# A change to a kernel

A Trainium2 kernel in Tile. Each change is traced through the code before it is run; then its result is given, and at the end why.

## The inputs

From the reference program:

~~~python
D_MODEL = 4096
BATCH = 1
SEQ = 256
DEPTH = 1
H_A = 16
QK_NOPE = 128
QK_ROPE = 64
QK_DIM_A = QK_NOPE + QK_ROPE
V_DIM_A = 128
Q_LORA = 1024
KV_LORA = 512
ROPE_THETA = 10000.0
H_B = 16
HEAD_DIM_B = 128
IDX_HEADS = 32
IDX_DIM = 64
TOPK_MAX = 256
N_BUCKETS = 32
MAX_DISTANCE = 128
Q_BLOCK = 128
EPS = 1e-6
WIDTH_A = H_A * V_DIM_A
WIDTH_B = H_B * HEAD_DIM_B
COL_SIZES = [
    Q_LORA,
    KV_LORA,
    QK_ROPE,
    H_B * HEAD_DIM_B,
    HEAD_DIM_B,
    HEAD_DIM_B,
    IDX_HEADS * IDX_DIM,
    IDX_DIM,
    IDX_HEADS,
    WIDTH_A,
    WIDTH_B,
    D_MODEL,
    D_MODEL,
]
IN_COLS = int(sum(COL_SIZES))
SPLIT_POINTS = [int(v) for v in np.cumsum(COL_SIZES)[:-1]]
kernel_name = "hybrid_mla_dsa_gated_merge"
_drawn_inputs = setup_inputs
def setup_inputs(seed: int = 0) -> dict:
    key = jax.random.key(seed)
    ks = jax.random.split(key, 20)
    f32 = jnp.float32
    nrm = lambda k, shape, fan: jax.random.normal(k, shape, f32) * (fan ** -0.5)
    gain = lambda k, n: 1.0 + 0.05 * jax.random.normal(k, (n,), f32)
    x = jax.random.normal(ks[0], (BATCH, SEQ, D_MODEL), f32)
    offset = jax.random.randint(ks[1], (BATCH, 1), 0, 1024, dtype=jnp.int32)
    positions = offset + jnp.arange(SEQ, dtype=jnp.int32)[None, :]
    return {
        "x": x,
        "positions": positions,
        "g_pre": gain(ks[2], D_MODEL),
        "w_in": nrm(ks[3], (D_MODEL, IN_COLS), D_MODEL),
        "g_q_lat": gain(ks[4], Q_LORA),
        "g_kv_lat": gain(ks[5], KV_LORA),
        "w_uq": nrm(ks[6], (Q_LORA, H_A * QK_DIM_A), Q_LORA),
        "w_ukv": nrm(ks[7], (KV_LORA, H_A * (QK_NOPE + V_DIM_A)), KV_LORA),
        "g_qn_a": gain(ks[8], QK_DIM_A),
        "g_kn_a": gain(ks[9], QK_DIM_A),
        "g_qn_b": gain(ks[10], HEAD_DIM_B),
        "g_kn_b": gain(ks[11], HEAD_DIM_B),
        "t5_bias": 0.5 * jax.random.normal(ks[12], (N_BUCKETS, H_B), f32),
        "p_a": nrm(ks[13], (WIDTH_A, D_MODEL), WIDTH_A),
        "p_b": nrm(ks[14], (WIDTH_B, D_MODEL), WIDTH_B),
        "w_o": nrm(ks[15], (D_MODEL, D_MODEL), D_MODEL),
    }
def setup_inputs(seed=0):
    import zlib
    import numpy as np
    out = dict(_drawn_inputs(seed))
    spreads = {}
    factors = {'g_pre': 3.266,
     'g_q_lat': 8.0,
     'g_kv_lat': 8.0,
     'g_qn_a': 8.0,
     'g_kn_a': 8.0,
     'g_qn_b': 8.0,
     'g_kn_b': 8.0,
     't5_bias': 3.109}
    for name, (base, spread) in spreads.items():
        noise = np.random.default_rng([zlib.crc32(name.encode()), seed]).standard_normal(out[name].shape)
        drawn = base * np.exp(spread * noise) if base else spread * noise
        out[name] = __import__('jax').numpy.asarray(drawn.astype(out[name].dtype))
    for name, factor in factors.items():
        out[name] = (out[name] * factor).astype(out[name].dtype)
    return out
~~~

## The kernel

This version passes the check below. Parts that the changes do not touch are left out, as marked.

~~~python
from collections import deque
from contextlib import ExitStack
import concourse.bass as bass
import concourse.tile as tile
from concourse import mybir
from concourse._compat import with_exitstack
from concourse.masks import make_identity
F32 = mybir.dt.float32
F32R = mybir.dt.float32r
BF16 = mybir.dt.bfloat16
I32 = mybir.dt.int32
AF = mybir.ActivationFunctionType
# ... lines 13 to 15 left out
P = 128
S = 256
# ... lines 18 to 29 left out
C_GA, C_GB, C_MA, C_MB = 6048, 8096, 10144, 14240
# ... lines 31 to 35 left out
PACKING = {"w_in": (NARROW, WIDE), "w_uq": ([[(384 * j, 384)] for j in range(8)], []),
           "w_ukv": ([[(512 * j, 512)] for j in range(8)], []),
           "p_a": ([], WHOLE), "p_b": ([], WHOLE), "w_o": ([], WHOLE)}
def packed(name, w):
    import numpy as np
    narrow, wide = PACKING[name]
    parts = []
    for segs in narrow:
        a = [w[:, c0:c0 + wd] for c0, wd in segs]
# ... lines 45 to 50 left out
        parts.append(out.reshape(-1))
    for c0 in wide:
        parts.append(w[:, c0:c0 + 1024].reshape(-1, 2, P, 1024)[:, ::-1].transpose(0, 2, 1, 3).reshape(-1))
    return parts
class Packed:
    def __init__(self, ap, name, rows):
        self.ap, self.at = ap, {}
        narrow, wide = PACKING[name]
        o = 0
        for segs in narrow + [[(c0, 1024)] for c0 in wide]:
            n = sum(wd for _, wd in segs)
            self.at[segs[0][0]] = o, n
            o += rows * n
    def rows(self, c0, pair):
        o, n = self.at[c0]
        o += pair * P * 2 * n
        return self.ap[o:o + P * 2 * n].rearrange("(p c) -> p c", p=P)
@with_exitstack
def kernel_body(ctx: ExitStack, tc: tile.TileContext, x, positions, g_pre, w_in, g_q_lat,
                               g_kv_lat, w_uq, w_ukv, g_qn_a, g_kn_a, g_qn_b, g_kn_b, t5_bias, p_a, p_b,
# ... lines 71 to 73 left out
    of = out[0]
    w_in, w_uq, w_ukv, p_a, p_b, w_o = (
        Packed(w, name, rows) for w, name, rows in (
            (w_in, "w_in", D), (w_uq, "w_uq", 1024), (w_ukv, "w_ukv", 512), (p_a, "p_a", 2048), (p_b, "p_b", 2048),
# ... lines 78 to 81 left out
    cp.tile([P, (-(nc.sbuf_base + 2 * 32 + P * 4) % 512) // 4], F32, name="fill")
    big = ctx.enter_context(tc.tile_pool(name="big", bufs=1))
    rp = ctx.enter_context(tc.tile_pool(name="fill2", bufs=1, side="right"))
    rp.tile([P, 120], F32, name="fill2")
    st_stack = ExitStack()
    st = st_stack.enter_context(tc.tile_pool(name="stream", bufs=1, side="right"))
    wk_stack = ExitStack()
    cq = wk_stack.enter_context(tc.tile_pool(name="consts2", bufs=1))
# ... lines 90 to 101 stand in the diff
        def __init__(self, eng, fixed, rate):
            self.eng, self.fixed, self.rate, self.credit = eng, fixed, rate, 0.0
        def __getattr__(self, name):
            fn = getattr(self.eng, name)
            def call(*args, **kw):
                out = args[0] if args else kw["out"]
                size = out
                if name in ("tensor_reduce",):
# ... lines 110 to 118 left out
    def copy_scaled(dst, src, scale=None):
        if scale is None:
            act.copy(dst, src)
        else:
            act.activation(dst, src, AF.Copy, scale=scale)
    def split(hi, lo, src, g=None):
        copy_scaled(hi, src, g)
        if g is None:
            dve.tensor_tensor(lo, src, hi.bitcast(F32), op=ALU.subtract)
        else:
            dve.scalar_tensor_tensor(lo, src, g, hi.bitcast(F32), op0=ALU.mult, op1=ALU.subtract)
    def mm3(o, ah, al, bh, bl, start, stop):
        nc.tensor.matmul(o, ah, bh, start=start, stop=False)
        nc.tensor.matmul(o, al, bh, start=False, stop=False)
        nc.tensor.matmul(o, ah, bl, start=False, stop=stop)
    def split_stacked(t, src):
        for e in range(2):
            own, other = slice(64 * e, 64 * e + 64), slice(64 - 64 * e, 128 - 64 * e)
            act.copy(t[e][own], src[own])
            dve.tensor_tensor(t[e][other], src[own], t[e][own].bitcast(F32), op=ALU.subtract)
    def flat(t):
        return t.rearrange("p a t -> p (a t)")
# ... lines 141 to 151 left out
    held = {"acc": 0, "nat": 0}
    LIMIT = {"nat": 3, "s": 2, "pth": 2, "qth": 2, "o": 2, "sq": 1, "mts": 2}
    def acquire(what):
        while held.get(what, 0) >= LIMIT[what]:
            yield
        held[what] = held.get(what, 0) + 1
# ... lines 158 to 160 left out
    def spawn(gen, ready=None, lane="prep", space=1):
        pending.append((gen, ready, lane, space))
# ... lines 163 to 168 left out
    def tick(share=(1.4, 1.6)):
        clock["t"] += 1
        for p in list(pending) if not clock["stalled"] else ():
            gen, ready, lane, space = p
            if clock["t"] >= lanes.get(lane, 0) and (ready is None or ready()):
                pending.remove(p)
                active.append(gen)
# ... lines 176 to 188 left out
    def idle():
        while len(active) > 1 or pending:
            yield
    def drain():
        while active or pending:
# ... lines 194 to 203 left out
    def run_streams():
# ... lines 205 to 207 left out
        def dma(i):
# ... lines 209 to 211 left out
            raw = st.tile([P, 1024], F32, name="raw", bufs=4)
            raws[i] = raw[:, :2 * width(i)].rearrange("p (k c) -> p k c", k=2)
            n2 = 2 * sum(s[1] for s in segs)
            src = w.rows(segs[0][0], u)
            for a in (slice(0, n2 // 2), slice(n2 // 2, n2)) if i == 0 else (slice(0, n2),):
                nc.sync.dma_start(raw[:, a], src[:, a])
# ... lines 218 to 221 left out
        def hi_part(i):
# ... lines 223 to 225 left out
            for ks in k_parts(i):
                nc.scalar.copy(t[:, ks, :width(i)], raws[i][:, ks, :])
        def lo_part(i):
# ... lines 229 to 232 left out
            for ks in k_parts(i):
                nc.vector.tensor_tensor(t[:, ks, :wd], raws[i][:, ks, :], his[i][:, ks, :wd].bitcast(F32),
                                        op=ALU.subtract)
# ... lines 236 to 251 left out
        nc.scalar.copy(h0[:, 1, :], raws[0][:, 1, :])
        for kk in range(2):
            nc.vector.tensor_tensor(l0[:, kk, :], raws[0][:, kk, :], h0[:, kk, :].bitcast(F32), op=ALU.subtract)
# ... lines 255 to 263 left out
        for i, (spec, u) in enumerate(units):
            stat, w, segs, done, pre, each = spec
            if u == 0:
                if pre is not None:
                    pre()
                while held["acc"] >= 2:
# ... lines 270 to 283 left out
            for kk in range(2):
                k = 2 * u + kk
                xh, xl = stat[1](k)
                if i == 0:
                    for m in range(2):
                        ms = slice(m * P, (m + 1) * P)
                        nc.tensor.matmul(accm[m][:, :wd], xh[:, ms], his[0][:, kk, :wd], start=k == 0, stop=False)
                        nc.tensor.matmul(accm[m][:, :wd], xl[:, ms], his[0][:, kk, :wd], start=False, stop=False)
# ... lines 292 to 295 left out
                    for m in range(2):
                        ms = slice(m * P, (m + 1) * P)
                        nc.tensor.matmul(accm[m][:, :wd], xh[:, ms], los[0][:, kk, :wd], start=False, stop=False)
                else:
                    for m in range(2):
                        ms = slice(m * P, (m + 1) * P)
                        mm3(accm[m][:, :wd], xh[:, ms], xl[:, ms], his[i][:, kk, :wd], los[i][:, kk, :wd],
                            k == 0, k == nk - 1)
                if kk == 0:
                    if each is not None:
# ... lines 306 to 312 left out
    busy_bank = ps_at.tile([P, 2, S], F32, name="at")
    def keep_busy(n):
        for _ in range(n):
            nc.tensor.matmul(flat(busy_bank), zeros[:, :P], zeros, start=True, stop=True)
# ... lines 317 to 324 left out
    def rsqrt_mean(dst, ssum, n, n_el):
        dve.tensor_scalar(dst, ssum, 1.0 / n, EPS, op0=ALU.mult, op1=ALU.add)
# ... lines 327 to 337 left out
    G_PRE, G_Q, G_KV, G_QB, G_KB, G_QA, G_KA = 0, 32, 40, 44, 45, 46, 47
# ... lines 339 to 348 left out
    bp = b_stack.enter_context(tc.tile_pool(name="bpool", bufs=1))
# ... lines 350 to 357 left out
    def split_blocks(hi, lo, k0, tr, g0, between=None):
        if between is not None:
            between()
        for a in range(2):
            copy_scaled(hi[:, k0 + a, :], tr[:, a * S:(a + 1) * S], gcol(g0 + a))
        for a in range(2):
            dve.scalar_tensor_tensor(lo[:, k0 + a, :], tr[:, a * S:(a + 1) * S], gcol(g0 + a),
                                     hi[:, k0 + a, :].bitcast(F32), op0=ALU.mult, op1=ALU.subtract)
    xth, xtl = [], []
    for c in range(8):
        xth.append(big.tile([P, 4, S], F32R, name=f"h{c}"))
        xtl.append(big.tile([P, 4, S], F32R, name=f"l{c}"))
    stat_x = (KT, lambda k: (xth[k // 4][:, k % 4, :], xtl[k // 4][:, k % 4, :]))
    xnat = {}
    def x_dma(c, part=None):
        if c >= 8:
            return
        if c not in xnat:
            xnat[c] = flat(nat_tile())
        k0, k1 = (0, 4) if part is None else (2 * part, 2 * part + 2)
        nc.sync.dma_start(xnat[c][:, S * k0:S * k1], flat(xt[:, 4 * c + k0:4 * c + k1, :]))
# ... lines 379 to 383 left out
    def x_square(c):
        if c >= 8:
            return
        sq = xsum if c == 0 else flat(wk.tile([P, 2, 512], F32, name="sq"))
        act.activation(sq, xnat[c], AF.Square)
        if c > 0:
            dve.tensor_tensor(xsum, xsum, sq, op=ALU.add)
# ... lines 391 to 412 left out
    def each_first(u):
# ... lines 414 to 417 left out
        elif u > 0:
# ... lines 419 to 421 left out
    def x_dma_consts():
        dve.memset(cst_sb, 0.0)
        nc.gpsimd.dma_start(cst_sb, cst)
        nc.gpsimd.dma_start(flat(grot), grots)
# ... lines 426 to 430 left out
        def later():
# ... lines 432 to 437 left out
        spawn(later())
# ... lines 439 to 446 left out
    def row_scale():
        ssr = bp.tile([P, 2], F32, name="ssr")
        dve.tensor_tensor(xsum[:, 0:512], xsum[:, 0:512], xsum[:, 512:1024], op=ALU.add)
        dve.tensor_tensor(xred, xsum[:, 0:S], xsum[:, S:2 * S], op=ALU.add)
# ... lines 451 to 544 left out
    def t5():
# ... lines 546 to 548 left out
        part = bp.tile([P, 16], BF16, name="part")
# ... lines 550 to 600 left out
    def index_head(cell, j, sp, a, e):
# ... lines 602 to 604 left out
        lg = ps_at.tile([P, 2, S], F32, name="at")
# ... lines 606 to 615 left out
        for m in range(2):
            dve.scalar_tensor_tensor(score[:, m, :], rl[:, m, :], wix[:, m, h:h + 1], score[:, m, :],
                                     op0=ALU.mult, op1=ALU.add)
# ... lines 619 to 637 left out
    def topk():
# ... lines 639 to 646 left out
        dve.tensor_tensor(score, score, cm, op=ALU.add)
        for h4 in range(4):
            for m in range(2):
                yield
                dst = bias[:, m, h4 * 4:(h4 + 1) * 4, :]
                dve.tensor_tensor(dst, dst, score[:, m, None, :].to_broadcast([P, 4, S]), op=ALU.add)
            state["masked"] = h4
    def softmax_pv(s, nmx, sign, vh, vl, o_dst):
        sm = wk.tile([P, 2], F32, name="sm", bufs=4)
        for m in range(2):
            act.activation(s[:, m, :], s[:, m, :], AF.Exp, bias=nmx[:, m:m + 1], scale=sign,
# ... lines 658 to 667 left out
        split(flat(ph), flat(pl), transpose4(lambda sc, m: s[:, m, sc * P:(sc + 1) * P]))
# ... lines 669 to 671 left out
        pv = ps_at.tile([P, 2, S], F32, name="at")
# ... lines 673 to 675 left out
        act.copy(o_dst, pv[:, 0, :])
# ... lines 677 to 682 left out
    def b_prep(qn, cell, j):
# ... lines 684 to 687 left out
        dve.tensor_reduce(rq, sq.rearrange("p m (h d) -> p m h d", d=P), axis=AX.X, op=ALU.add)
# ... lines 689 to 692 left out
        for hp in range(2):
            yield from acquire("qth")
            qh, ql = q_pair_tiles()
            split(flat(qh), flat(ql), transpose4(lambda a, m: qn[:, m, (hp * 2 + a) * P:(hp * 2 + a + 1) * P]),
# ... lines 697 to 704 left out
    def b_head(cell, j, hh):
# ... lines 706 to 711 left out
        lg = ps_at.tile([P, 2, S], F32, name="at")
# ... lines 713 to 718 left out
        for m in range(2):
            dve.scalar_tensor_tensor(s[:, m, :], lg[:, m, :], cell["rq"][:, m, hh:hh + 1], bias[:, m, h, :],
                                           op0=ALU.mult, op1=ALU.add)
# ... lines 722 to 742 left out
    def gate(br, j, now=True):
        c0 = (C_GA if br == "a" else C_GB) + 512 * j
        def post(sg):
            gos = []
            for hp in range(2):
# ... lines 748 to 750 left out
                gos.append(go)
# ... lines 752 to 769 left out
        def done(acc):
            sg = yield from get_nat()
            act.credit -= 2.6
            for m in range(2):
                act.activation(sg[:, m, :], acc[:, m, :], AF.Silu, scale=r[:, m:m + 1])
# ... lines 775 to 777 left out
        return stream(stat_x, w_in, [(c0, 512)], done, now=now)
# ... lines 779 to 790 left out
    def latent(cn, i, dsth, dstl, k0, g0):
# ... lines 792 to 797 left out
        for kp in range(2):
            tr = transpose4(lambda a, m: cn[:, m, (kp * 2 + a) * P:(kp * 2 + a + 1) * P])
            split_blocks(dsth, dstl, k0 + kp * 2, tr, g0 + kp * 2)
            yield
        release("nat")
        if i == 1:
            dve.tensor_tensor(A["r2"], A["ssl"][:, :, 0], A["ssl"][:, :, 1], op=ALU.add)
# ... lines 805 to 807 left out
    def done_latent(i):
        def done(acc):
# ... lines 810 to 813 left out
            hs, ls, k0, g0 = (("cqh", "cql", 0, G_Q), ("cqh", "cql", 4, G_Q + 4), ("ckh", "ckl", 0, G_KV))[i]
            spawn(latent(cn, i, A[hs], A[ls], k0, g0))
# ... lines 816 to 822 left out
    def a_q(qn, cell):
# ... lines 824 to 830 left out
        split(flat(qh), flat(ql), transpose4(lambda a, m: q4[:, m, a, 0:P]), gcol(G_QA))
# ... lines 832 to 836 left out
        dve.tensor_reduce(rq, sq[:, :, :384].rearrange("p m (h d) -> p m h d", d=192), axis=AX.X, op=ALU.add)
# ... lines 838 to 850 left out
    def a_k(kn, cell, pr):
# ... lines 852 to 859 left out
        dve.tensor_reduce(rk, sq4, axis=AX.X, op=ALU.add)
        release("sq")
        dve.tensor_tensor(rk, rk, sskr[:, :, None].to_broadcast([P, 2, 2]), op=ALU.add)
# ... lines 863 to 866 left out
        split(vh, vl, kv4[:, :, :, P:])
# ... lines 868 to 879 left out
        while pr > 1 and ("a", 2 * pr - 3) not in started:
# ... lines 881 to 883 left out
        split(flat(kth), flat(ktl), transpose4(lambda a, m: knn[:, m, a, :]), gcol(G_KA))
# ... lines 885 to 887 left out
        split(flat(krh), flat(krl), transpose4(lambda a, m: krp[:, m, a].rearrange("p r d -> p (r d)")))
        cell["k"] = (kth, ktl, krh, krl)
        cell["v"] = (vh, vl)
    def a_head(cell, pr, a):
# ... lines 892 to 899 left out
        lg = ps_at.tile([P, 2, S], F32, name="at")
# ... lines 901 to 907 left out
        started.add(("a", 2 * pr + a))
        s = f32_tile()
        nmx = wk.tile([P, 2], F32, name="nmx", bufs=4)
        for m in range(2):
            dve.tensor_tensor_reduce(out=s[:, m, :], in0=lg[:, m, :], in1=cm[:, m, :],
                                     scale=cell["rq"][:, m, a:a + 1], scalar=3.0e38, op0=ALU.add, op1=ALU.min,
# ... lines 914 to 940 left out
    started = set()
    def merge_gate(b):
        return stream(stat_x, w_in, [(C_MA + 512 * b, 512)], done_ma(b), each=each_pack if b else None, now=False)
    def plan_attention():
        q0, k0 = pair(0)
        plan.extend(q0 + k0)
        for n, cuts in enumerate((((1, 0, 3), (2, 5, 8), (3, 10, 13)), ((4, 0, 3), (5, 5, 8), (6, 10, 13)), ((7, 0, 3),), ())):
# ... lines 948 to 956 left out
    F = {"h": xth, "l": xtl, "blocks": 0}
# ... lines 958 to 960 left out
    QUARTERS = [(m, h) for m in range(2) for h in range(2)]
    wide_stack = ExitStack()
    def open_wide():
        A["stack"].close()
        wk_stack.close()
        F["px"] = ctx.enter_context(tc.tile_pool(name="sumpool", bufs=1))
        F["pa"] = ctx.enter_context(tc.tile_pool(name="wide", bufs=1))
    def split_w(hi, lo, src):
# ... lines 969 to 975 stand in the diff
        ps = (4 * g, 4 * g + 2) if g < 4 else EXTRA
        if g < 4:
            hl = [F["px"].tile([P, len(ps), 3, P], F32R, name=f"{q}{g}") for q in ("xh", "xl")]
        else:
            t = more_tile()
            hl = [t[:, 0], t[:, 1]]
        for i, p in enumerate(ps):
            SUMS[p] = flat(hl[0][:, i]), flat(hl[1][:, i])
        return hl
    def a_sums(sums, a):
        v = nc.vector.tensor_tensor
        a11, a21, a12, a22 = (a[:, :, q, :] for q in range(4))
        s1, s2, s4 = (sums[:, :, q, :] for q in range(3))
        v(s1, a21, a22, op=ALU.add)
        v(a21, a21, a11, op=ALU.subtract)
        v(s2, s1, a11, op=ALU.subtract)
        v(s4, a12, s2, op=ALU.subtract)
    def pair_of(q, p):
        return flat(F[q][p // 2][:, 2 * (p % 2):2 * (p % 2) + 2, :])
    def pack(ps, t, tiles=None, now=True):
# ... lines 996 to 999 left out
        for i in range(n):
            nc.vector.tensor_tensor(t[:, 512 * i:512 * i + 512], hl["h"][i].bitcast(F32), hl["l"][i].bitcast(F32),
                                    op=ALU.add)
        a_sums(sums, a)
        xh, xl = tiles or sum_tiles(ps[0] // 4)
        def rest():
            for i in range(n):
                nc.scalar.copy(hl["h"][i][:, P:2 * P], a[:, i, 1, :])
            nc.scalar.copy(xh, sums)
            for i in range(n):
                nc.vector.tensor_tensor(hl["l"][i][:, P:2 * P], a[:, i, 1, :], hl["h"][i][:, P:2 * P].bitcast(F32),
                                        op=ALU.subtract)
            nc.vector.tensor_tensor(xl, sums, xh.bitcast(F32), op=ALU.subtract)
        if not now:
            return rest
        rest()
    def wraw():
        return F["pa"].tile([P, 4, 512], F32, name="wraw", bufs=3)
    def out_sig(d, sg, b):
        nc.gpsimd.dma_start(sig_d[d][:, 512 * b:512 * b + 512].rearrange("(m p) c -> p m c", p=P), sg)
    def done_ma(b):
        def done(acc):
# ... lines 1022 to 1025 left out
            for m in range(2):
                nc.scalar.activation(sg[:, m, :], acc[:, m, :], AF.Sigmoid, scale=r[:, m:m + 1])
# ... lines 1028 to 1037 left out
    def each_pack(u):
        for rest in F.pop("rests", ()):
            rest()
        cc = PACKS.get(u // 2 if u % 2 == 0 else 8 + u // 2)
        if cc is not None:
            F["rests"] = [pack((4 * cc, 4 * cc + 2), flat(wraw()), now=False)]
    plan_attention()
    sched = []
    def block(w, c0, order, end, base=0, fourth=False, last=False):
# ... lines 1047 to 1057 stand in the diff
            tr = [bank() for _ in range(2)]
            at = [flat(ps_at.tile([P, 2, S], F32, name="at")) for _ in range(2)]
            return [tr[0], tr[1], at[0], at[1]]
        t = [ps_acc.tile([P, 2, 512], F32, name="acc") for _ in range(2)]
        return [t[0][:, 0], t[0][:, 1], t[1][:, 0], t[1][:, 1]]
    def banks_c(b):
        if b["c"] is None:
            b["c"] = dict(zip(QUARTERS, bank_set(b["sets"][0])))
        return b["c"]
    def banks_s(b):
        if b["s"] is None:
            b["s"] = dict(zip(("p1", "p7", "p5", "p6"), bank_set(b["sets"][1])))
        return b["s"]
# ... lines 1071 to 1077 stand in the diff
        kind, p, b = u["kind"], u["p"], u["b"]
        F["nraw"] = (F.get("nraw", 0) + 1) % 4
        if F["nraw"] == 0 and b["fourth"]:
            t = spare()[:, 0:2048].rearrange("p (q c) -> p q c", q=4)
        else:
            t = wraw()
        raws[i] = t
        nc.sync.dma_start(flat(t), b["w"].rows(b["c0"], p))
    def new_a(c):
        F["h"][c] = big.tile([P, 4, S], F32R, name=f"h{c}")
        F["l"][c] = big.tile([P, 4, S], F32R, name=f"l{c}")
        return F["h"][c], F["l"][c]
    def tail_set():
# ... lines 1091 to 1118 stand in the diff
    def split_parts(parts):
        for hi, _, src in parts:
            nc.scalar.copy(hi, src)
        for hi, lo, src in parts:
            nc.vector.tensor_tensor(lo, src, hi.bitcast(F32), op=ALU.subtract)
    def pack_raw(sums, raw):
        a_sums(sums.rearrange("p (c q t) -> p c q t", c=1, q=3), raw.rearrange("p (c q t) -> p c q t", c=1, q=4))
    landed = {}
    def spare():
        if "spare" not in F:
            F["spare"], F["half"] = F["pa"].tile([P, 3072], F32, name="spare"), 0
        return F["spare"]
    def spare_half():
        h = F["half"] = 1 - F["half"]
        x, s = ((0, 1024), (2048, 1536))[h]
        return spare()[:, x:x + 1024], spare()[:, s:s + 384]
    def load_chunk(c, heads):
        x, sums = landed[c] = spare_half()
        if heads:
            nc.gpsimd.dma_start(x, flat(go_d[c // 4][:, 4 * (c % 4):4 * (c % 4) + 4, :]))
            return
        nc.gpsimd.dma_start(x, flat(mt_d[:, 4 * c:4 * c + 4, :]))
        nc.gpsimd.dma_start(sums, flat(ms_d[:, c]))
    def make_chunk(c, heads):
        x, sums = landed.pop(c)
        h, l = new_a(c)
        parts = [(flat(h), flat(l), x)]
        ps = [p for p in (2 * c, 2 * c + 1) if not heads or p in PACKED_HEADS][:1]
        for p in ps:
            if p not in F["sums"]:
                sum_tiles(p // 4)
                F["sums"] = (4 * (p // 4), 4 * (p // 4) + 2)
            if heads:
                pack_raw(sums, x[:, 512 * (p - 2 * c):512 * (p - 2 * c) + 512])
            parts.append(SUMS[p] + (sums,))
        split_parts(parts)
    def load_extra():
        landed["e"] = spare_half()[0][:, 0:384 * len(EXTRA)]
        nc.gpsimd.dma_start(landed["e"], ms_d[:, 8:8 + len(EXTRA)].rearrange("p c q t -> p (c q t)"))
# ... lines 1158 to 1170 stand in the diff
            return
# ... lines 1172 to 1180 stand in the diff
                if "extra" not in F:
                    F["extra"] = sum_tiles(4)
                i = EXTRA.index(p)
                F["rest"] = pack((p,), flat(wsum()), [t[:, i:i + 1] for t in F["extra"]], now=False)
            else:
                if not F.get("late"):
                    xh, xl = sum_tiles(3)
                    F["late"] = [(xh[:, i:i + 1], xl[:, i:i + 1]) for i in range(2)]
                F["rest"] = pack((p,), flat(wsum()), F["late"].pop(0), now=False)
            return
        if kind == "d":
            raw = flat(misc())
            xh, xl = sum_tiles(3)
            F["late"] = [(xh[:, 1:2], xl[:, 1:2])]
            w = flat(wsum())[:, 0:384]
            pack_raw(w, raw[:, 0:512])
            parts = []
            for q in (1, 0):
                h, l = new_a(6 + q)
                parts.append((flat(h), flat(l), raw[:, 1024 * q:1024 * q + 1024]))
            parts.append(SUMS[12] + (w,))
            split_parts(parts)
            return
        raw = raws[i]
# ... lines 1205 to 1220 stand in the diff
        if kind == "p":
# ... lines 1222 to 1235 stand in the diff
        mm3(o, ah, al, bh, bl, new, stop)
    def unit_q(i, u):
        b = u["b"]
        cb = banks_c(b)
        for low in range(2):
            for kk in (1, 0):
                k = 2 * (b["base"] + u["p"]) + kk
                for m, h in QUARTERS:
                    a = [F[q][k // 4][:, k % 4, m * P:(m + 1) * P] for q in "hl"]
                    o = cb[m, h]
                    if low:
                        nc.tensor.matmul(o, a[0], los[i][:, 2 * (1 - kk) + h, :], start=False, stop=False)
                        continue
                    for x in a:
                        nc.tensor.matmul(o, x, his[i][:, 2 * (1 - kk) + h, :], start=id(o) not in b["on"], stop=False)
                        b["on"].add(id(o))
    def unit_s(i, u):
        b = u["b"]
        p = b["base"] + u["p"]
# ... lines 1255 to 1272 stand in the diff
        for m, h in quarters:
            for kk in range(2):
                k = 2 * (b["base"] + u["p"]) + kk
                ah, al = F["h"][k // 4][:, k % 4, m * P:(m + 1) * P], F["l"][k // 4][:, k % 4, m * P:(m + 1) * P]
                product(b, cb[m, h], ah, al, his[i][:, 2 * (1 - kk) + h, :], los[i][:, 2 * (1 - kk) + h, :], u["last"] and kk == 1)
            if after is not None:
                after(m, h)
    def ev_tiles():
        return [F["pb"].tile([P, 512], F32, name=f"ev{i}") for i in range(4)]
    def sums_early(b):
        e = b["ev"] = dict(zip(QUARTERS, quarter_tiles() if b["w"] is p_b else ev_tiles()))
        s = b["s"]
        v = nc.vector.tensor_tensor
        nc.scalar.copy(e[0, 0], s["p1"])
        v(e[0, 1], s["p6"], e[0, 0], op=ALU.add)
        v(e[1, 0], s["p7"], e[0, 1], op=ALU.add)
        v(e[0, 1], s["p5"], e[0, 1], op=ALU.add)
        v(e[1, 1], s["p5"], e[1, 0], op=ALU.add)
    def sum_late(b, m, h, cs=slice(0, 512)):
        e = b["ev"][m, h]
# ... lines 1293 to 1301 stand in the diff
            def finish(m):
                for h in range(2):
# ... lines 1304 to 1313 stand in the diff
    def end_gb(b):
        def silu(m):
            for h in range(2):
                e = b["ev"][m, h]
                nc.scalar.activation(e, e, AF.Silu, scale=r[:, m:m + 1])
        F["gate"] = b["ev"]
        for h in range(2):
            sum_late(b, 1, h)
        later.append((1, lambda: silu(1)))
        later.append((2, lambda: silu(0)))
    values = {}
    def load_value(c):
        values[c] = spare_half()[0]
        o = oa_d[:, 4 * c:4 * c + 4, :] if c < 2 else ob_d[:, 4 * c - 8:4 * c - 4, :]
        nc.gpsimd.dma_start(values[c], flat(o))
    def transpose_gate(g, sets):
        e = F["gate"]
        banks = transpose_block(e, sets)
        for j2, q in enumerate(QUARTERS):
            nc.scalar.copy(e[q], banks[j2])
        def finish():
            for j2, q in enumerate(QUARTERS):
                t = values[2 * g + j2 // 2][:, 512 * (j2 % 2):512 * (j2 % 2) + 512]
                nc.vector.tensor_tensor(t, t, e[q], op=ALU.mult)
            for c in (2 * g, 2 * g + 1):
# ... lines 1339 to 1359 stand in the diff
        for m in range(2):
            nc.gpsimd.dma_start(flat(misc()[:, 2 * m:2 * m + 2, :]),
                                sig_d[d][m * P:(m + 1) * P, 1024 * cb:1024 * cb + 1024])
    def times_sig(e, m):
        for h in range(2):
            nc.vector.tensor_tensor(e[m, h], e[m, h], misc()[:, 2 * m + h, :], op=ALU.mult)
    def end_pa(b):
        def finish(m):
            times_sig(b["ev"], m)
            if m == 1:
                load_sig(1, b["c0"] // 1024)
        F["merged"] = b["ev"]
        later.append((2, lambda: join(b, 1)))
        later.append((3, lambda: finish(0)))
        later.append((5, lambda: finish(1)))
    def end_pb(b):
        def finish():
            for m in range(2):
                times_sig(b["ev"], m)
                for h in range(2):
                    a = F["merged"][m, h]
                    nc.vector.tensor_tensor(a, a, b["ev"][m, h], op=ALU.add)
        for q in QUARTERS:
            sum_late(b, *q)
        later.append((1, finish))
    def transpose_merged(cb, sets):
        banks = transpose_block(F["merged"], sets)
        for j2 in range(4):
            nc.scalar.copy(misc()[:, j2, :], banks[j2])
        if cb < 3:
            later.append((1, lambda: keep_merged(cb)))
    def transpose_block(e, sets):
        banks = bank_set(sets[1])
# ... lines 1393 to 1399 left out
    def keep_merged(cb):
        t = flat(misc())
        a = t.rearrange("p (c q t) -> p c q t", c=2, q=8)
        todo = [(2 * cb, F["px"].tile([P, 2, 3, P], F32R, name="xh2"), a[:, :, 0:4])]
        if cb == 0:
            todo.append((8, F["px"].tile([P, 2, 3, P], F32R, name="xl2"), a[:, :, 4:8]))
# ... lines 1406 to 1409 left out
        nc.gpsimd.dma_start(flat(mt_d[:, 8 * cb:8 * cb + 8, :]), t)
    for cb in range(4):
        oa = f"p0 p1 p2 t{cb - 1} p3 s4 p5 s6 p7".split()
        ob = "p0 p1 p2 p3 s4 p5 s6 p7".split()
        if cb == 0:
            oa = "L2 p0 g1 L3 p1 g2 L4 p2 p3 g3 L5 s4 g4 L6 p5 s6 g5 L7 p7".split()
            ob = "p0 g6 p1 g7 p2 p3 s4 p5 s6 p7".split()
        elif cb == 3:
            oa = "p0 p1 p2 t2 l0 p3 s4 m0 l1 p5 s6 m1 l2 p7".split()
            ob = "l3 p0 m2 l4 p1 p2 m3 l5 p3 s4 m4 p5 s6 m5 p7".split()
        block(p_a, 1024 * cb, oa, end_pa)
        block(p_b, 1024 * cb, ob, end_pb, base=8)
    def at_out(ap, c0, m, h):
        return ap[m * P:(m + 1) * P, c0 + 512 * h:c0 + 512 * h + 512]
    def add_x(b, m, h):
        nc.gpsimd.dma_start(b["ev"][m, h], at_out(xf, b["c0"], m, h), accum_op=ALU.add)
    def end_out(b):
        def finish():
            for q in QUARTERS:
# ... lines 1429 to 1444 stand in the diff
        if b["w"] is p_a and u["at"] == 6:
            load_sig(0, b["c0"] // 1024)
    def run_wide():
# ... lines 1448 to 1454 stand in the diff
            if b is not None:
                on_unit(u)
                while first:
                    first.pop(0)()
                upto = next((j for j in units if j > i and sum(i < k <= j for k in units) == 2), len(sched) - 1)
                while done < upto:
                    done += 1
                    prep(done)
                for j in [j for j in loads if j > done][:3 + (b is not None and b["fourth"])]:
                    raw_dma(j)
                for n, f in list(later):
                    later.remove((n, f))
                    if n > 1:
                        later.append((n - 1, f))
                    else:
                        f()
            if u["kind"] == "t":
                transpose_merged(u["p"], u["sets"])
            elif u["kind"] == "b":
                load_value(u["p"])
            elif u["kind"] == "T":
                transpose_gate(u["p"], u["sets"])
            elif u["kind"] in "Ll":
                load_chunk(u["p"], u["kind"] == "L")
            elif u["kind"] in "gm":
                make_chunk(u["p"], u["kind"] == "g")
            elif u["kind"] == "e":
# ... lines 1482 to 1488 stand in the diff
                        nc.sync.dma_start(F["x"][:, j, :], at_out(xf, b["c0"], m, h))
                unit_s(i, u)
                if u["last_s"]:
                    sums_early(b)
                    if b["end"] is None:
                        for j, q in enumerate(QUARTERS):
                            nc.vector.tensor_tensor(b["ev"][q], b["ev"][q], F["x"][:, j, :], op=ALU.add)
            elif u["kind"] == "p" and u["last"] and b["end"] is None:
                def after(m, h):
                    for q in range(2) if (m, h) == (1, 1) else (None,):
                        cs = slice(0, 512) if q is None else slice(256 * q, 256 * q + 256)
                        sum_late(b, m, h, cs)
# ... lines 1501 to 1507 stand in the diff
                unit_q(i, u)
            if b is not None and u["last"] and b["end"] is not None:
                b["end"](b)
            for d in (raws, tops, los, hits, lots):
                d.pop(i, None)
    def pre(*fs):
        def go():
# ... lines 1515 to 1526 left out
def _constants():
# ... lines 1528 to 1530 left out
    for b in range(N_BUCKETS):
        if b == 0:
            thr[b] = -1.0e9
        elif b < half:
# ... lines 1535 to 1542 left out
_INS = ["x", "positions", "g_pre", "w_in", "g_q_lat", "g_kv_lat", "w_uq", "w_ukv", "g_qn_a", "g_kn_a",
        "g_qn_b", "g_kn_b", "t5_bias", "p_a", "p_b", "w_o"]
def _layouts(x, positions, g_pre, g_q_lat, g_kv_lat, g_qn_a, g_kn_a, g_qn_b, g_kn_b, t5_bias):
# ... lines 1546 to 1550 left out
    posn = np.concatenate([np.broadcast_to(pos, (P, S)), pos.reshape(2, P).T,
                           np.repeat(pos.reshape(4, 64), 32, axis=0)], axis=1)
    shifted = np.concatenate([np.zeros_like(t5_bias[:1]), t5_bias[:-1]])
    return [("xt", x[0].reshape(S, KT, P).transpose(2, 1, 0)), ("gcols", np.concatenate(cols).T),
            ("grots", np.broadcast_to(rots, (P, 128))), ("posn", posn),
            ("t5n", np.concatenate([np.tile(t5_bias, (4, 1)), np.tile(shifted, (4, 1))], axis=1))]
def kernel(**inputs):
# ... lines 1558 to 1569 left out
    for name, a in feeds:
        arrays[f"in_{name}"] = a
        args.append(nc.dram_tensor(f"in_{name}", a.shape, _mybir.dt.from_np(a.dtype), kind="ExternalInput").ap())
    o = nc.dram_tensor("out_0", (1, S, D), F32, kind="ExternalOutput").ap()
# ... lines 1574 to 1577 left out
~~~

## The check

Each version is built for the chip and then run in the instruction-level simulator with its race detector on. The run must end, and the outputs must be finite and agree with the reference within bounds. A version can fail by a data race, a semaphore race, a deadlock, NaN or inf, wrong values, a read of memory that it has not written, or a refusal by the build. The simulator fills memory that was never written with NaN and refuses most reads of bytes that still belong to an earlier tile. Tile gives a tile its slot at its first write; tiles of one tag take their slots in the order in which the code first writes them, while other ready work may be reordered; a deadlock over slots is found when the kernel is built. The race detector takes semaphore waits and drains, with what follows from them, as order. Queue order serves between TensorE's matmuls and transposes, except in the row-tile case below; on another engine it does not order a compute instruction's write after an earlier compute instruction's read, whatever the distance. It also counts as data races, when nothing orders them, two engines on one PSUM bank and 32-partition quadrant, reads included; two matmuls from different row tiles of one tiling mode into one bank and quadrant; and two Pool instructions in which different Q7 cores both read or both write the same 16 partitions, the cores being counted from each operand's start partition. A wait on an engine's compute instruction covers its earlier compute instructions. Most reads of SBUF or PSUM bytes last written under another tensor's name are refused, padding included.

## Change 1, to the kernel above

~~~diff
--- before.py
+++ after.py
@@ -90,12 +90,12 @@
     ps_acc = ctx.enter_context(tc.tile_pool(name="ps_acc", bufs=2, space=PSUM))
     ps_tr = ctx.enter_context(tc.tile_pool(name="ps_tr", bufs=2, space=PSUM))
     ps_at = ctx.enter_context(tc.tile_pool(name="ps_at", bufs=2, space=PSUM))
-    EXTRA = (1, 3)
     dp = ctx.enter_context(tc.tile_pool(name="scratch", bufs=1, space=bass.MemoryType.DRAM))
     ob_d = dp.tile([P, NH, S], F32, name="ob_d")
     oa_d = dp.tile([P, NH // 2, S], F32, name="oa_d")
     go_d = [dp.tile([P, NH, S], F32, name=f"go_d{i}") for i in range(2)]
     mt_d = dp.tile([P, KT, S], F32, name="mt_d")
+    EXTRA = (1, 3)
     ms_d = dp.tile([P, 8 + len(EXTRA), 3, P], F32, name="ms_d")
     sig_d = [dp.tile([S, D], F32, name=f"sig_d{i}") for i in range(2)]
     class Meter:
@@ -969,7 +969,9 @@
         nc.scalar.copy(hi, src)
         nc.vector.tensor_tensor(lo, src, hi.bitcast(F32), op=ALU.subtract)
     def wsum():
-        return F["pa"].tile([P, 3, 512], F32, name="wsum")
+        if "wsum" not in F:
+            F["wsum"] = F["pa"].tile([P, 3, 512], F32, name="wsum")
+        return F["wsum"]
     def more_tile():
         return F["py"].tile([P, 2, len(EXTRA), 3, P], F32R, name="more")
     def sum_tiles(g):
@@ -1047,11 +1049,11 @@
         seq = [(u[0], int(u[1:])) if isinstance(u, str) else u for u in order]
         sets = ("cs", "sc")[F["blocks"] % 2]
         F["blocks"] += 1
-        b = {"w": w, "c0": c0, "end": end, "base": base, "sets": sets, "fourth": fourth, "last": last, "join": None, "on": set(), "c": None, "s": None, "ev": None}
-        prods = [i for i, u in enumerate(seq) if u[0] in "spq"]
-        last_s = max([i for i in prods if seq[i][0] == "s"], default=None)
+        b = {"w": w, "c0": c0, "end": end, "base": base, "sets": sets, "fourth": fourth, "last": last, "on": set(), "c": None, "s": None, "ev": None}
+        prods = [i for i, u in enumerate(seq) if u[0] in "spqz"]
+        last_s = max([i for i in prods if seq[i][0] in "sz"], default=None)
         for i, (kind, p) in enumerate(seq):
-            sched.append({"kind": kind, "p": p, "b": b if kind in "spq" else None, "last_s": i == last_s, "sets": sets,
+            sched.append({"kind": kind, "p": p, "b": b if kind in "spqz" else None, "last_s": i == last_s, "sets": sets,
                           "last": i == prods[-1], "at": prods.index(i) if i in prods else None})
     def bank_set(which):
         if which == "c":
@@ -1071,7 +1073,7 @@
     raws, tops, his, los, hits, lots = {}, {}, {}, {}, {}, {}
     asked = set()
     def raw_dma(i):
-        if i >= len(sched) or i in asked or sched[i]["kind"] not in "spq":
+        if i >= len(sched) or i in asked or sched[i]["kind"] not in "spqz":
             return
         asked.add(i)
         u = sched[i]
@@ -1091,28 +1093,19 @@
         return F["pb"].tile([P, 6, 512], F32R, name="set1")
     def sum_parts(b):
         F["nset"] = 1 - F.get("nset", 1)
-        if b["w"] is p_a or b["w"] is p_b:
-            F["nset"] = 0
-        if F["nset"]:
+        if F["nset"] and b["w"] is not p_a and b["w"] is not p_b:
             t = tail_set()
             return t[:, 0:3], t[:, 3:6]
+        F["nset"] = 0
         return [F["pb"].tile([P, 3, 512], F32R, name=f"set0{q}") for q in "hl"]
-    def join_tiles(b):
-        if b["join"] is None:
-            if b["w"] is p_a:
-                b["join"] = [flat3(F["px"].tile([P, 2, 3, P], F32R, name=q))[:, 0:512] for q in ("xh2", "xl2")] * 2
-            else:
-                h, l = sum_parts(b)
-                b["join"] = [h[:, 0], h[:, 1], l[:, 0], l[:, 1]]
-        return b["join"]
-    def flat3(t):
-        return t.rearrange("p c q t -> p (c q t)")
     def branch_set():
         if "set" not in F:
             F["set"] = tail_set()
         return F["set"]
     def misc():
         return branch_set()[:, 0:4].bitcast(F32)
+    def flat3(t):
+        return t.rearrange("p c q t -> p (c q t)")
     def quarter_tiles():
         t = more_tile().rearrange("p q c a t -> p (q c a t)").bitcast(F32)
         return [t[:, 512 * i:512 * i + 512] for i in range(2)] + [branch_set()[:, i].bitcast(F32) for i in (4, 5)]
@@ -1158,13 +1151,14 @@
     def make_extra():
         xh, xl = sum_tiles(4)
         split_parts([(flat3(xh), flat3(xl), landed.pop("e"))])
+    behind = []
     def end_prep():
-        if "behind" in F:
-            F.pop("behind")()
+        while behind:
+            behind.pop(0)()
     def prep(i):
         prep_one(i)
-        if "rest" in F and i < len(sched) and sched[i]["kind"] in "spq":
-            assert sched[i]["kind"] != "s"
+        if "rest" in F and i < len(sched) and sched[i]["kind"] in "spqz":
+            assert sched[i]["kind"] not in "sz"
             F.pop("rest")()
     def prep_one(i):
         if i >= len(sched) or i in his:
@@ -1172,9 +1166,9 @@
         u = sched[i]
         kind, p = u["kind"], u["p"]
         his[i] = None
-        if kind not in "spqkd":
+        if kind not in "spqzkd":
             return
-        if kind != "s":
+        if kind in "kd":
             end_prep()
         if kind == "k":
             if p in EXTRA:
@@ -1205,16 +1199,20 @@
         v = nc.vector.tensor_tensor
         def low(lo, hi, src):
             v(lo, src, hi.bitcast(F32), op=ALU.subtract)
-        if kind == "s":
-            t = tops[i] = wsum()
+        if kind in "sz":
+            t = wsum()
             v(t[:, 0:2, :], raw[:, 3, None, :].to_broadcast([P, 2, 512]), raw[:, 1:3, :], op=ALU.subtract)
-            end_prep()
+        end_prep()
+        if kind in "sz":
             v(t[:, 2, :], raw[:, 1, :], t[:, 1, :], op=ALU.subtract)
         h = his[i] = F["pa"].tile([P, 4, 512], F32R, name="whi", bufs=3)
         l = los[i] = F["pa"].tile([P, 4, 512], F32R, name="wlo", bufs=3)
+        def low_by_dma(q):
+            nc.scalar.activation(l[:, q:q + 2, :], raw[:, q:q + 2, :], AF.Copy, scale=-1.0)
+            nc.gpsimd.dma_start(flat(l[:, q:q + 2, :]), u["b"]["w"].rows(u["b"]["c0"], p)[:, 512 * q:512 * q + 1024],
+                                accum_op=ALU.add)
         if kind == "q":
-            nc.scalar.activation(l[:, 2:4, :], raw[:, 2:4, :], AF.Copy, scale=-1.0)
-            nc.gpsimd.dma_start(flat(l[:, 2:4, :]), u["b"]["w"].rows(u["b"]["c0"], p)[:, 1024:2048], accum_op=ALU.add)
+            low_by_dma(2)
             nc.scalar.copy(h, raw)
             low(l[:, 0:2, :], h[:, 0:2, :], raw[:, 0:2, :])
             return
@@ -1222,14 +1220,17 @@
             split_w(h, l, raw)
             return
         ht, lt = hits[i], lots[i] = sum_parts(u["b"])
+        if kind == "z":
+            low_by_dma(0)
         nc.scalar.copy(h[:, 0:3, :], raw[:, 0:3, :])
-        low(l[:, 0:3, :], h[:, 0:3, :], raw[:, 0:3, :])
-        fourth = F["pb"].tile([P, 512], F32, name="fourth")
-        v(fourth, raw[:, 0, :], t[:, 2, :], op=ALU.subtract)
         nc.scalar.copy(ht, t)
-        nc.scalar.copy(h[:, 3, :], fourth)
-        low(lt, ht, t)
-        F["behind"] = lambda: low(l[:, 3, :], h[:, 3, :], fourth)
+        if kind == "s":
+            low(l[:, 0:2, :], h[:, 0:2, :], raw[:, 0:2, :])
+        v(raw[:, 3, :], raw[:, 0, :], t[:, 2, :], op=ALU.subtract)
+        nc.scalar.copy(h[:, 3, :], raw[:, 3, :])
+        low(lt[:, 0:2, :], ht[:, 0:2, :], t[:, 0:2, :])
+        low(l[:, 2:4, :], h[:, 2:4, :], raw[:, 2:4, :])
+        behind.append(lambda: low(lt[:, 2, :], ht[:, 2, :], t[:, 2, :]))
     def product(b, o, ah, al, bh, bl, stop):
         new = id(o) not in b["on"]
         b["on"].add(id(o))
@@ -1255,18 +1256,19 @@
         h, l = pair_of("h", p), pair_of("l", p)
         xh, xl = SUMS[p]
         bh, bl, th, tl = his[i], los[i], hits[i], lots[i]
-        sb = banks_s(b)
+        sb, cb = banks_s(b), banks_c(b)
         def q(t, j):
             return t[:, j * P:(j + 1) * P]
         end = u["last_s"]
-        product(b, sb["p1"], q(h, 0), q(l, 0), bh[:, 2, :], bl[:, 2, :], end)
-        cb = banks_c(b)
-        product(b, cb[0, 0], q(h, 2), q(l, 2), bh[:, 0, :], bl[:, 0, :], False)
-        product(b, cb[0, 1], q(xh, 2), q(xl, 2), bh[:, 1, :], bl[:, 1, :], False)
-        product(b, sb["p7"], q(h, 1), q(l, 1), th[:, 0, :], tl[:, 0, :], end)
-        product(b, sb["p5"], q(xh, 0), q(xl, 0), th[:, 1, :], tl[:, 1, :], end)
-        product(b, sb["p6"], q(xh, 1), q(xl, 1), th[:, 2, :], tl[:, 2, :], end)
-        product(b, cb[1, 0], q(h, 3), q(l, 3), bh[:, 3, :], bl[:, 3, :], False)
+        parts = [(cb[0, 0], q(h, 2), q(l, 2), bh[:, 0, :], bl[:, 0, :], False),
+                 (cb[0, 1], q(xh, 2), q(xl, 2), bh[:, 1, :], bl[:, 1, :], False),
+                 (sb["p7"], q(h, 1), q(l, 1), th[:, 0, :], tl[:, 0, :], end),
+                 (sb["p5"], q(xh, 0), q(xl, 0), th[:, 1, :], tl[:, 1, :], end),
+                 (sb["p1"], q(h, 0), q(l, 0), bh[:, 2, :], bl[:, 2, :], end),
+                 (cb[1, 0], q(h, 3), q(l, 3), bh[:, 3, :], bl[:, 3, :], False),
+                 (sb["p6"], q(xh, 1), q(xl, 1), th[:, 2, :], tl[:, 2, :], end)]
+        for part in (parts[2:] + parts[:2] if u["kind"] == "z" else parts):
+            product(b, *part)
     def unit_p(i, u, after=None, quarters=QUARTERS):
         b = u["b"]
         cb = banks_c(b)
@@ -1293,9 +1295,16 @@
         nc.vector.tensor_tensor(e[:, cs], b["c"][m, h][:, cs], e[:, cs], op=ALU.add)
     def join(b, m):
         for h in range(2):
-            t = join_tiles(b)[2 * m + h].bitcast(F32)
+            if b["w"] is p_a:
+                t = F["px"].tile([P, 2, 3, P], F32R, name="xh2" if h == 0 else "xl2")
+                t = t.rearrange("p c q t -> p (c q t)")[:, 0:512].bitcast(F32)
+            else:
+                t = spare()[:, 2048 + 512 * h:2560 + 512 * h]
             nc.scalar.copy(t, b["c"][m, h])
             nc.gpsimd.dma_start(b["ev"][m, h], t, accum_op=ALU.add)
+    def rest(b):
+        for q in QUARTERS if b["last"] else QUARTERS[2:]:
+            sum_late(b, *q)
     later, first = [], []
     def end_sig(d, c0):
         def end(b):
@@ -1304,10 +1313,7 @@
                     e = b["ev"][m, h]
                     nc.scalar.activation(e, e, AF.Sigmoid, scale=r[:, m:m + 1])
                     nc.gpsimd.dma_start(sig_d[d][m * P:(m + 1) * P, c0 + 512 * h:c0 + 512 * h + 512], e)
-            if b["last"]:
-                later.append((2, lambda: join(b, 1)))
-            else:
-                first.append(lambda: join(b, 1))
+            first.append(lambda: rest(b))
             later.append((3, lambda: finish(0)))
             later.append((5, lambda: finish(1)))
         return end
@@ -1339,21 +1345,21 @@
                 h0 = 4 * ((c + 2) % 4)
                 nc.gpsimd.dma_start(flat(go_d[0 if c < 2 else 1][:, h0:h0 + 4, :]), values[c])
         later.append((1, finish))
-    mixed = "p5 q7 s0 q9 s1 s2 s3 q11 s4 s6 q13 s8 s10 s12 s14 p15".split()
+    mixed = "p5 s0 s1 q7 s2 s3 q9 s4 s6 q11 s8 s10 q13 s12 s14 p15".split()
     gates = [(1, 0), ("g", 0), (0, 1), ("g", 1), (1, 1), ("g", 2)] + [(d, cb) for cb in (2, 3) for d in range(2)]
     for n, (d, cb) in enumerate(gates):
         order = mixed
         if d == "g":
             if n == 1:
-                order = "p3 p5 s0 k3 q7 s1 s2 p9 s4 s6 q11 s8 s10 q13 s12 s14 p15".split()
+                order = "p3 p5 s0 k3 q7 s1 s2 q9 s4 s6 q11 s8 s10 q13 s12 s14 p15".split()
             block(w_in, C_GA + 1024 + 1024 * cb, order, end_gb, fourth=True)
             continue
         if n in (2, 4, 6):
-            order = f"q5 b{n - 2} b{n - 1} q7 T{n // 2 - 1} s0 q9 s1 s2 s3 q11 s4 s6 s8 q13 s10 s12 s14 p15".split()
+            order = f"q5 b{n - 2} b{n - 1} q7 T{n // 2 - 1} s0 s1 q9 s2 s3 s4 q11 s6 s8 q13 s10 s12 s14 p15".split()
         if n == 0:
             order = "p1 p3 q5 s0 k1 q7 s2 s4 k12 q9 s6 k14 q11 s8 s10 q13 s12 s14 p15".split()
         if n == len(gates) - 1:
-            order = "p5 q7 s0 q9 s1 s2 s3 L0 q11 s4 s6 s8 L1 p13 s10 s12 s14 g0 p15".split()
+            order = "p5 s0 s1 q7 s2 s3 p9 s4 s6 L0 p11 s8 s10 L1 p13 s12 s14 g0 p15".split()
         block(w_in, (C_MA, C_MB)[d] + 1024 * cb, order, end_sig(d, 1024 * cb),
               fourth=n not in (2, 4, 6, len(gates) - 1), last=n == len(gates) - 1)
     def load_sig(d, cb):
@@ -1429,16 +1435,16 @@
                 add_x(b, *q)
             for q in QUARTERS:
                 nc.gpsimd.dma_start(at_out(of, b["c0"], *q), b["ev"][q])
-        first.append(lambda: join(b, 1))
+        first.append(lambda: rest(b))
         later.append((3, finish))
     for cb in range(4):
         order = mixed
         if cb == 0:
-            order = "p5 p7 t3 e0 q9 q11 d3 x0 s0 s1 q13 s2 s3 s4 p14 s6 s8 s10 s12 p15".split()
+            order = "p5 p7 t3 e0 p9 q11 d3 x0 s0 s1 q13 s2 s3 q14 s4 s6 s8 s10 s12 p15".split()
         elif cb == 1:
-            order = "p5 p7 s0 k14 q9 s1 s2 s3 q11 s4 s6 q13 s8 s10 s12 s14 p15".split()
+            order = "p5 s0 s1 k14 q7 s2 s3 q9 s4 s6 q11 s8 s10 p13 s12 s14 p15".split()
         elif cb == 3:
-            order = "p5 p7 s0 q9 s1 s2 s3 q11 s4 s6 s8 s10 s12 s14 p13 p15".split()
+            order = "p5 s0 s1 p7 s2 s3 p9 s4 s6 p11 s8 s10 s12 s14 p13 p15".split()
         block(w_o, 1024 * cb, order, end_out if cb < 3 else None, fourth=cb > 0)
     def on_unit(u):
         b = u["b"]
@@ -1448,7 +1454,7 @@
         F["py"] = ctx.enter_context(tc.tile_pool(name="sumpool2", bufs=1, side="right"))
         F["pb"] = ctx.enter_context(tc.tile_pool(name="wide2", bufs=1, side="right"))
         units = [i for i, u in enumerate(sched) if u["b"] is not None]
-        loads = [i for i, u in enumerate(sched) if u["kind"] in "spq"]
+        loads = [i for i, u in enumerate(sched) if u["kind"] in "spqz"]
         done = 1
         for i, u in enumerate(sched):
             b = u["b"]
@@ -1482,7 +1488,7 @@
                 load_extra()
             elif u["kind"] == "x":
                 make_extra()
-            elif u["kind"] == "s":
+            elif u["kind"] in "sz":
                 if u["last_s"] and b["end"] is None:
                     F["x"] = wraw()
                     for j, (m, h) in enumerate(QUARTERS):
@@ -1501,7 +1507,7 @@
                         nc.sync.dma_start(at_out(of, b["c0"], m, h)[:, cs], b["ev"][m, h][:, cs])
                 unit_p(i, u, after, [(0, 0), (1, 0), (0, 1), (1, 1)])
             elif u["kind"] == "p" and u["last"] and b["w"] is not p_b:
-                unit_p(i, u, lambda m, h, b=b: join(b, 0) if (m, h) == (0, 1) else None)
+                unit_p(i, u, lambda m, h, b=b: join(b, 0) if (m, h) == (0, 1) and not b["last"] else None)
             elif u["kind"] == "p":
                 unit_p(i, u)
             elif u["kind"] == "q":
~~~

### Trace

1. Hunks in order.
 - `EXTRA = (1, 3)` moves below `mt_d`, still above `ms_d`.
 - `wsum()` caches one `[P, 3, 512]` tile of pool `wide`.
 - `block` drops key `"join"`; the kind strings become `"spqz"`.
 - `sum_parts` is rewritten, `join_tiles` removed, `flat3` moved.
 - `behind` becomes a list, and `end_prep` moves in `prep_one`.
 - `low_by_dma` factors the accumulate DMA. Kind `s` loses tile `fourth`, writes `raw[:, 3, :]`, and defers `lt[:, 2, :]` instead of `l[:, 3, :]`.
 - `unit_s` reorders its seven products.
 - `join` stages in `xh2`/`xl2` for `p_a`, else in `spare()[:, 2048:3072]`.
 - New `rest(b)` adds quarters by `sum_late`; `end_sig` and `end_out` use it.
 - The `w_in` and `w_o` orders change, and `join(b, 0)` is skipped for the `last` block.

2. Names. `ms_d` is the first visible reader of `EXTRA` and still follows it. `flat3` is called in `make_extra`, which runs from `run_wide`, after the definition. `rest` inside `pack` and the loop variable in `each_pack` are locals, so they do not replace the new one. No printed order contains a `z`, so the `low_by_dma(0)` branch is dead. For `q`, `low_by_dma(2)` gives columns 1024:2048, the old slice.

3. Does the cached `wsum` get overwritten while the deferred line still needs it? Take s0 then s1. Prep of s0 ends with `behind.append(lambda: low(lt[:, 2, :], ht[:, 2, :], t[:, 2, :]))`. Prep of s1 writes `t[:, 0:2, :]`, then `end_prep()` reads `t[:, 2, :]`, and only then `v(t[:, 2, :], ...)` overwrites it. The early write touches rows 0 and 1, whose readers were all emitted in prep of s0. For `k` and `d`, `if kind in "kd": end_prep()` runs before `pack` or `pack_raw` writes. The old tag had one slot, so no space is added.

4. Does a `pack` remainder outlive its `wsum` data? `F["rest"]` runs after the next product's prep, which must not be `s`. The followers are k3→q7, k1→q7, k12→q9, k14→q11 and, in `w_o` cb 1, k14→q7. A `q` prep never writes `wsum`, and the assert holds.

5. Is `lt[:, 2]` written before the matmul that reads it? At unit i, `upto` is the second product ahead, so prep of the next product, with its `end_prep()`, has been emitted before `unit_s(i)`. Every block ends in p15, so each `s` has a follower. Closed by `while done < upto`.

6. The in-place fourth: `v(raw[:, 3, :], raw[:, 0, :], t[:, 2, :])`. Earlier readers of `raw[:, 3]` are only the broadcast subtraction; `nc.scalar.copy(h[:, 0:3, :], raw[:, 0:3, :])` does not read row 3. Then `h[:, 3]` copies the new row, and `low(l[:, 2:4, :], h[:, 2:4, :], raw[:, 2:4, :])` covers rows 2 and 3. With rows 0:2 from the `s` branch, all four rows of `l` are written, and `lt` gets 0:2 plus the deferred 2. Values equal the old ones. The write after read on VectorE is a tracked dependency of one tile. The deferred line no longer touches `raw`, so `wraw` slots are released by prep alone.

7. Slots of the operand sets. `nset` toggles 1, 0, 1 across w_in and w_o and stays 0 in p_a and p_b, as before; only the toggles made by `join_tiles` are gone. Middle trip, n = 2, `s2 s3 s4`: at s2 prep reaches s4, which wants the set s2 uses. That prep waits for unit s2's matmuls. Unit s2 needs prep s2 and its deferred line, emitted in prep s3 earlier, so nothing in its needs lies behind the waiting copy. No cycle. `whi`/`wlo` have three slots for i, i+1 and i+2.

8. `set1` against `branch_set`. In w_o cb 0, s0 is the first toggle to 1 and takes a new `set1` tile. Its prep is emitted at p9 (ahead: q11, s0), after t3 wrote `misc()`, after d3's prep read it, and after `end_pb`'s finish at p5. No later `misc()` use is printed.

9. Does `join` overwrite live bytes of `spare`? Half 1 is also 2048:3072, and raws use 0:2048 only. `join(b, 0)` runs at each non-last block's p15. In n = 2, 4, 6 the values are loaded after q5 and finished one unit after q7's iteration, both inside the block, so the next `join` finds them dead and the previous one precedes them. L0 and L1 lie in block 9, where `not b["last"]` skips `join`. In w_o cb 0 the extra sums are consumed at x0, long before p15. The copy fills all 512 columns before the DMA reads them; Tile waits for that copy.

10. For `p_a`, two joins make fresh `xh2`/`xl2` tiles, the second two units into p_b. `keep_merged` takes those tags only after the next p_a's t unit, and p_a/p_b use s4 and s6 alone (pairs 4, 6, 12, 14), so sums 8 and 10 are not needed there.

11. Is every quarter summed once? Non-last: `join(b, 0)` adds (0,0) and (0,1), and `QUARTERS[2:]` is (1,0), (1,1). Last: `rest` adds all four. `end_gb` keeps its own `sum_late(b, 1, h)`, and `end_pa` its `join(b, 1)`. `finish(0)` comes at count 3, after `first`. `sum_late` has one PSUM input, which the Trainium skill's PSUM page allows VectorE.

12. PSUM banks. With `p5 s0`, the s set of the new block is the c set of the old one. `rest` is emitted at p5's iteration, before `banks_s` in s0, so the release is reachable. T in n = 2 precedes s0 and follows `silu(0)` at q7. Each quarter is its own bank, and `product` starts each on first use, so reordering the products changes no start; stop flags are carried.

13. Orders. Mixed: 5,0,1,7,2,3,9,4,6,11,8,10,13,12,14,15, sixteen once each. n = 1, 2, 9 and w_o cb 0, 1, 3 also count to sixteen. s1 in n = 1 follows k1 of n = 0; s3 first appears in n = 2, after k3. In w_o cb 0, q13, q14 and s12 follow d3, and s1 follows x0. g0 in block 9 replaces chunk 0 after its readers s0 and s1.

14. Weighing: no fault stands. Space shrinks by `fourth`. The riskiest new access is the read of the shared `wsum` row 2 by the deferred subtraction, closed by `end_prep()` placed ahead of `v(t[:, 2, :], ...)`; next is `join`'s staging in `spare`, closed by the `last` test and the block positions. The forecast is a pass, with left-out lines as the residual risk.

Verdict before the run: it passes the check (chance of passing: 83 in 100).

### Result

The version passed the check.

## Why change 1 passed

A near version deadlocked:

~~~text
DeadlockException: Deadlock detected!
Tile wsum_9200 (needed by I-9201, InstTensorTensor from kernel.py::1202) is waiting for a slot of tag 'wsum' (without tag= or offset=, a tile's tag is its name) of pool 'wide' (bufs=1); all of that tag's slots are held by wsum_9162.
Tile wraw_9215 (needed by I-9216, InstDMACopy from kernel.py::1085) is waiting for a slot of tag 'wraw' (without tag= or offset=, a tile's tag is its name) of pool 'wide' (bufs=3); all of that tag's slots are held by wraw_9049, wraw_9136, wraw_9175.
If the tiles on a line above must be live at the same time, raise bufs= for their tag or give some of them another tag.
  line 1578, in kernel: with _tile.TileContext(nc) as tc:
~~~

From that version to this one:

~~~diff
--- before.py
+++ after.py
@@ -970,5 +970,7 @@
         nc.vector.tensor_tensor(lo, src, hi.bitcast(F32), op=ALU.subtract)
     def wsum():
-        return F["pa"].tile([P, 3, 512], F32, name="wsum")
+        if "wsum" not in F:
+            F["wsum"] = F["pa"].tile([P, 3, 512], F32, name="wsum")
+        return F["wsum"]
     def more_tile():
         return F["py"].tile([P, 2, len(EXTRA), 3, P], F32R, name="more")
~~~

The riskiest place is the shared work tile. In kind `s`, prep leaves one reader behind: `behind.append(lambda: low(lt[:, 2, :], ht[:, 2, :], t[:, 2, :]))`. The next `s` prep first writes `t[:, 0:2, :]`, and only then calls `end_prep()`.

In the near version each `wsum()` call made a new tile of a one-slot tag. Its first write needs the slot while the old tile's last reader is still to be emitted behind that write. The message fits: `wsum_9200`, needed by I-9201, an InstTensorTensor, waits while `wsum_9162` holds every slot. I-9201 is likely the `v(t[:, 0:2, :], ...)` line. The `wraw_9215` line likely follows from the stalled preps, which still read their raw tiles.

The original kernel also asked for a slot before `end_prep()` in kind `s`. There the deferred line wrote `l` from `h` and `fourth` and never touched `t`, so the old `wsum` could be released.

Here `if "wsum" not in F` keeps one tile, so no second slot is requested. Rows 0:2 do not overlap row 2, and `end_prep()` precedes `v(t[:, 2, :], ...)`, so row 2 is read before it is overwritten. The rule, a slot is taken at the first write and freed after the last access, shows in the message and the code.

On a chip. No chip run of this version is shown, and a pass in the simulator leaves that open.

The trace in hindsight. The forecast was right. Step 3 decided it: row 2 is read by `end_prep()` before it is rewritten. It did not say that a new tile per call would deadlock.

False steps, none affecting the outcome:
- Step 5, "Every block ends in p15": the `p_a` and `p_b` blocks end in p7; each `s` still has a follower.
- Step 6, "no longer touches `raw`": the old deferred line read `fourth`, not `raw`.
- Step 7, "toggles 1, 0, 1": `1 - F.get("nset", 1)` gives 0 first.
- Step 9, "each non-last block's p15": `p_a` joins at p7, `p_b` never calls `join(b, 0)`, and the final `w_o` block takes another branch.

Step 8 leaned on no later `misc()` use being printed, while some lines are left out. The pass settles its doubt and those over `spare` and the banks, for the simulator.

To carry over. When a change defers a reader of a one-slot tile into the next prep, check whether that prep's first write asks for a new tile of the tag before the deferred reader is emitted. If one tile is kept instead, check that the early write misses the rows still to be read.
